# A change to a kernel

A Trainium2 kernel in raw Bass. Each change is traced through the code before it is run; then its result is given, and at the end why.

## The inputs

From the reference program:

~~~python
D_MODEL = 1024
BATCH = 1
SEQ = 512
DEPTH = 1
DEC_BATCH = 8
DEC_SEQ = 8
PAST_LEN = 2048
PAGE_SIZE = 128
N_HEADS = 8
N_KV = 2
HPG = N_HEADS // N_KV
HEAD_DIM = 64
ATTN_WIDTH = N_HEADS * HEAD_DIM
POOL_WIDTH = D_MODEL - ATTN_WIDTH
POOL_WINDOWS = (2, 4, 8, 16)
N_POOL_GROUPS = len(POOL_WINDOWS)
POOL_GROUP = POOL_WIDTH // N_POOL_GROUPS
POOL_HIST = max(POOL_WINDOWS) - 1
BLK = 64
N_SELECT = 16
WINDOW = 512
CMP_HIDDEN = 2 * HEAD_DIM
D_FF = 4 * D_MODEL
Q_BLOCK = 128
KV_WIDTH = N_KV * 2 * HEAD_DIM
PROJ_WIDTH = ATTN_WIDTH + 3 * KV_WIDTH + 3 * N_HEADS + POOL_WIDTH
SPLITS = (ATTN_WIDTH, ATTN_WIDTH + KV_WIDTH, ATTN_WIDTH + 2 * KV_WIDTH,
          ATTN_WIDTH + 3 * KV_WIDTH, ATTN_WIDTH + 3 * KV_WIDTH + 3 * N_HEADS)
BLOCKS_PER_PAGE = PAGE_SIZE // BLK
SCALE = HEAD_DIM ** -0.5
FORCE_SCORE = float(HPG + 1)
NORM_EPS = 1e-6
NEG = -1e30
kernel_name = "hymba_nsa_poolformer_decoder_step"
_drawn_inputs = setup_inputs
def setup_inputs(seed: int = 0) -> dict:
    key = jax.random.key(seed)
    ks = jax.random.split(key, 20)
    n_pages = PAST_LEN // PAGE_SIZE
    n_used = DEC_BATCH * n_pages
    n_pool = n_used + n_used // 4
    wk = min(WINDOW, PAST_LEN)
    nrm = lambda k, shape, scale=1.0: scale * jax.random.normal(k, shape, jnp.float32)
    page_table = jax.random.permutation(ks[0], n_pool)[:n_used].reshape(DEC_BATCH, n_pages).astype(jnp.int32)
    return {
        "x_prompt": nrm(ks[1], (BATCH, SEQ, D_MODEL)),
        "x_sample": nrm(ks[2], (DEC_BATCH, DEC_SEQ, D_MODEL)),
        "cache_cmp": nrm(ks[3], (DEPTH, n_pool, PAGE_SIZE, N_KV, 2, HEAD_DIM)),
        "cache_slc": nrm(ks[4], (DEPTH, n_pool, PAGE_SIZE, N_KV, 2, HEAD_DIM)),
        "state_win": nrm(ks[5], (DEPTH, DEC_BATCH, wk, N_KV, 2, HEAD_DIM)),
        "state_pool": nrm(ks[6], (DEPTH, DEC_BATCH, POOL_HIST, POOL_WIDTH)),
        "page_table": page_table,
        "g_attn": 1.0 + nrm(ks[7], (DEPTH, D_MODEL), 0.05),
        "w_in": nrm(ks[8], (DEPTH, D_MODEL, PROJ_WIDTH), D_MODEL ** -0.5),
        "cmp_pe": nrm(ks[9], (DEPTH, BLK, 2, HEAD_DIM), 0.1),
        "cmp_w1": nrm(ks[10], (DEPTH, 2, BLK, HEAD_DIM, CMP_HIDDEN), (BLK * HEAD_DIM) ** -0.5),
        "cmp_w2": nrm(ks[11], (DEPTH, 2, CMP_HIDDEN, HEAD_DIM), (2.0 / CMP_HIDDEN) ** 0.5),
        "w_pool": nrm(ks[12], (DEPTH, N_POOL_GROUPS, POOL_GROUP, POOL_GROUP), POOL_GROUP ** -0.5),
        "pool_scale": 1.0 + nrm(ks[13], (DEPTH, POOL_WIDTH), 0.1),
        "w_out": nrm(ks[14], (DEPTH, D_MODEL, D_MODEL), D_MODEL ** -0.5),
        "g_mlp": 1.0 + nrm(ks[15], (DEPTH, D_MODEL), 0.05),
        "w_up": nrm(ks[16], (DEPTH, D_MODEL, D_FF), D_MODEL ** -0.5),
        "w_down": nrm(ks[17], (DEPTH, D_FF, D_MODEL), D_FF ** -0.5),
        "g_final": 1.0 + nrm(ks[18], (D_MODEL,), 0.05),
    }
def setup_inputs(seed=0):
    import zlib
    import numpy as np
    out = dict(_drawn_inputs(seed))
    spreads = {}
    factors = {}
    for name, (base, spread) in spreads.items():
        noise = np.random.default_rng([zlib.crc32(name.encode()), seed]).standard_normal(out[name].shape)
        drawn = base * np.exp(spread * noise) if base else spread * noise
        out[name] = __import__('jax').numpy.asarray(drawn.astype(out[name].dtype))
    for name, factor in factors.items():
        out[name] = (out[name] * factor).astype(out[name].dtype)
    return out
~~~

## The kernel

This version passes the check below. Parts that the changes do not touch are left out, as marked.

~~~python
from contextlib import ExitStack
import concourse.bass as bass
from concourse import mybir
import numpy as np
ALU = mybir.AluOpType
ACT = mybir.ActivationFunctionType
AX = mybir.AxisListType
F32 = mybir.dt.float32
F32R = mybir.dt.float32r
BF16 = mybir.dt.bfloat16
I32 = mybir.dt.int32
U32 = mybir.dt.uint32
P = 128
D = 1024
KT_D = D // P
SEQ = 512
NB_SEQ = 8
DEC = 8
NS = NB_SEQ * DEC
TOK = SEQ + NS
HALF = TOK // 2
PTILES = SEQ // P
TILES = PTILES + 1
# ... lines 24 to 26 left out
HD = 64
NKV = 2
HPG = 4
# ... lines 30 to 32 left out
NBLK = PAST // BLK
# ... lines 34 to 51 left out
ROWW = GL0 + 24 - KV0
# ... lines 53 to 64 left out
def tables():
# ... lines 66 to 95 left out
    end = 64 * (np.arange(NBLK) + 1) - 1
# ... lines 97 to 101 left out
    pair = np.arange(NB_SEQ // 2)
# ... lines 103 to 121 left out
    at, out = 0, {}
# ... lines 123 to 128 left out
def view(v, *shape):
    if len(shape) == 1:
        return v
    names = "abcd"[:len(shape)]
    return v.rearrange(f"p ({' '.join(names)}) -> p {' '.join(names)}", **dict(zip(names, shape)))
LOW = KT_D * (ROWW + HPG * P)
# ... lines 135 to 140 left out
    at, out = start, {}
# ... lines 142 to 145 left out
def addresses():
    small, _ = tables()
    cw = columns(small)[1]
    core, low = stack(0, (("consts", cw), ("hT", KT_D * TOK), ("mixT", KT_D * TOK), ("small", 160), ("cols", 20),
                          ("zeros", 320), ("ones", P)))
    attention, zone = stack(low + LOW, (("rowsT", TILES * ROWW), ("qT", HPG * TOK), ("kT", 2 * TOK),
# ... lines 152 to 156 left out
    def sb(name, at, shape, dt=F32):
        return nc.alloc_sbuf_tensor_at(name, shape, dt, offset=SBUF0 + 4 * at)
    return sb
def place(nc, ctx, m):
    sb, a = placer(nc), addresses()
    small, _ = tables()
    m.ccols, cw = columns(small)
    m.consts = sb("consts", a["consts"], [P, cw])
    m.hT = sb("hT", a["hT"], [P, KT_D, TOK])
    m.mixT = sb("mixT", a["mixT"], [P, KT_D, TOK])
    m.small = sb("small", a["small"], [P, 160])
    m.cols = sb("cols", a["cols"], [P, 20])
# ... lines 169 to 174 stand in the diff
    m.banks = ctx.enter_context(nc.psum_tensor("banks", [P, 8, 512], F32))
    m.pb = [m.banks[:, i, :] for i in range(8)]
    pen = const(m, "pen").bitcast(BF16)
    m.pen_q = view(pen[:, 0:HPG * P], HPG, P)
    m.pen_k = pen[:, 512:1024]
    m.future, m.pick = view(pen[:, 1024:1280], 2, P), view(pen[:, 1280:1536], 2, P)
def place_project(nc, m):
    sb, a = placer(nc), addresses()
    low, zone = a["low"], a["zone"]
    m.x = sb("px", zone, [P, TILES, D])
    m.xh = sb("pxh", zone + 5120, [P, KT_D, TOK], F32R)
    m.xl = sb("pxl", a["mixT"], [P, KT_D, TOK], F32R)
# ... lines 187 to 190 left out
    slots = [zone + 19328] + [low + 2048 * s for s in range(3)]
# ... lines 192 to 201 left out
    m.rb = sb("prb", a["kT"], [P, TOK])
# ... lines 203 to 206 left out
def place_attention(nc, m):
    sb, a = placer(nc), addresses()
# ... lines 209 to 212 left out
    m.kT = sb("kT", a["kT"], [P, 2, TOK])
# ... lines 214 to 224 left out
    m.zone = sb("zone", a["zone"], [P, ZONE - LOW])
# ... lines 226 to 228 left out
    m.raw = [at(LOW, 2, CHUNKF), at(WORK + 5120, 2, CHUNKF)]
    m.w1 = [at(WORK + 5120 * s + 2 * CHUNKF, CHUNK_L, HID) for s in range(2)]
    z, low = a["zone"], a["low"]
# ... lines 232 to 255 left out
    m.sp = [at(w + 7744, 2720), m.rowsT[:, 0:4, :].rearrange("p a b -> p (a b)")[:, 0:2720]]
    a, n = m.ccols["pen"]
    m.skT = [m.kT[:, s, 0:SEQ] for s in range(2)] + m.spT[0:2] + [m.consts[:, a:a + 512], at(ZONE - 512, 512)]
    m.gt, m.eq = (m.qT[:, 2 * s:2 * s + 2, 0:SEQ].rearrange("p c (a b) -> p c a b", b=NBLK) for s in range(2))
def place_mlp(nc, m):
    sb, a = placer(nc), addresses()
# ... lines 262 to 274 stand in the diff
def bigconst(m, name):
    a, n = m.bcols[name]
# ... lines 277 to 283 left out
    at = (2 * n + e) * 4 + x
# ... lines 285 to 290 left out
def project(nc, m, sems, sem):
    pb = m.pb
# ... lines 293 to 302 left out
    xh_ready, xl_ready, wh_ready, wl_ready = sem("pxh_ready"), sem("pxl_ready"), sem("pwh_ready"), sem("pwl_ready")
    UNIT0 = 4
    rows_mm, ra_kept, rb_rows, unit_mm, tile_kept = (
# ... lines 306 to 310 left out
    sems.pool_kept, gate_step, idx_step = sem("pool_kept"), sem("gate_step"), sem("idx_step")
    pool_kept = sems.pool_kept
    sems.tile_kept, sems.ut_turned, sems.d_ready, sems.rows_b = tile_kept, ut_turned, d_ready, rb_rows
    sems.wl_ready, sems.states_out, sems.unit_mm = wl_ready, states_out, unit_mm
# ... lines 315 to 319 left out
    first = lambda i: 0 if i < PTILES else NS
# ... lines 321 to 328 left out
    def half(v, hf):
        return v[:, HALF * hf:HALF * hf + HALF]
    def on_sync(sp):
        sp.dma_start(m.consts[:, 0:P], m.c_small[:, 0:P]).then_inc(ident_in, 16)
# ... lines 333 to 335 left out
        for a, src in ((0, m.g_attn), (8, m.g_mlp), (16, m.pool_scale)):
            n = src.shape[1] // P
            sp.dma_start(m.colrows[a:a + n, :], src.rearrange("l (k p) -> (l k) p", p=P)).then_inc(cols_step, 16)
        wv = m.w_in_d[0].rearrange("(k p) n -> p k n", p=P)
        for c, (a, b) in enumerate(((KV0, KV0 + RA), (KV0 + RA, U0))):
# ... lines 341 to 343 left out
            if c == 0:
                sp.dma_start(m.consts[:, P:], m.c_small[:, P:]).then_inc(sems.const_in, 16)
# ... lines 346 to 354 left out
        sp.wait_ge(wl_ready, 4)
# ... lines 356 to 360 left out
        sp.wait_ge(wl_ready, UNIT0 + NU)
# ... lines 362 to 386 left out
    def on_gpsimd(pool):
# ... lines 388 to 392 left out
        pool.wait_ge(wl_ready, UNIT0 + 4)
        pool.wait_ge(sp_step, SP_TURNED)
        load_chunk(pool, m, sems, 0)
    def on_scalar(act):
        def square(i):
            act.activation(m.junk[first(i):P, :], m.x[first(i):P, i, :], ACT.Square,
                           accum_out=ss[first(i):P, i:i + 1]).then_inc(ss_ready, 1)
        def split_rows(c, h):
            act.wait_ge(rowsw_in[c][h], 16)
            act.activation(m.rows_h[c][:, 4 * h:4 * h + 4, :], m.rows_raw[c][:, 4 * h:4 * h + 4, :], ACT.Copy)\
               .then_inc(wh_ready, 1)
        def split_x(k):
            act.activation(m.xh[:, k, :], m.hT[:, k, :], ACT.Identity, scale=ga[:, k:k + 1]).then_inc(xh_ready, 1)
        def split_unit(u):
# ... lines 407 to 411 left out
            else:
                act.wait_ge(qw_in, 16)
                act.wait_ge(unit_mm, u - 3)
            act.activation(slot_unit(m.slot_h, u), raw_unit(u), ACT.Copy).then_inc(wh_ready, 1)
        def keep_rows(i):
            n, lo = rows(i), first(i)
            act.wait_ge(rows_mm, i + 1)
            src = pb[4 + i % 4]
            act.activation(m.rowsT[0:n, i, 0:KV], src[lo:P, 0:KV], ACT.Copy, scale=rstd[lo:P, i:i + 1])
            act.activation(m.rowsT[0:n, i, KV:2 * KV].rearrange("p (c g d) -> p g c d", c=2, g=NKV)[:, 0],
                           src[lo:P, KV:RA].rearrange("p (c d) -> p c d", c=2), ACT.Copy,
                           scale=rstd[lo:P, i:i + 1]).then_inc(ra_kept, 1)
# ... lines 424 to 464 left out
        for e, n in ((0, 4 * USAM), (1, 4 * USAM), (2, HIST)):
            act.wait_ge(ut_turned, e + 1)
            act.activation(m.utok[0:n, e, :], pb[5 + e][0:n, :], ACT.Copy).then_inc(ut_kept, 1)
# ... lines 468 to 473 left out
    def on_vector(dve):
# ... lines 475 to 488 left out
        def keep_rows(i):
            n, lo = rows(i), first(i)
            dve.wait_ge(rows_mm, TILES + i + 1)
            src, f = pb[4 + (TILES + i) % 4], rstd[lo:P, i:i + 1]
# ... lines 493 to 514 left out
        def mix(gi, steps):
            w = POOLW[gi]
            src, dst, other = m.uT[:, gi, :], m.pa, m.pbuf
            dve.wait_ge(tile_kept, gi + 1)
            s = 1
            while s < w:
# ... lines 521 to 525 left out
                src, dst, other = dst, other, dst
# ... lines 527 to 633 left out
    def on_tensor(pe):
        def project_rows(r):
# ... lines 636 to 643 left out
            for k in range(KT_D):
# ... lines 645 to 648 left out
                xh, xl = m.xh[:, k, t0:t0 + P], m.xl[:, k, t0:t0 + P]
                wh, wl = m.rows_h[c][:, k, :], m.rows_l[c][:, k, :]
# ... lines 651 to 654 left out
        def project_unit(u):
# ... lines 656 to 658 left out
            for k in range(KT_D):
                wh, wl = m.slot_h[u % 4][:, k, :], m.slot_l[u % 4][:, k, :]
# ... lines 661 to 666 left out
        for u in range(2 * TILES):
# ... lines 668 to 672 left out
            lo = first(i)
# ... lines 674 to 727 left out
    for hf in range(2):
# ... lines 729 to 737 left out
    pb = m.pb
# ... lines 739 to 961 left out
def prompt(nc, m, sems, sem):
    pb = m.pb
# ... lines 964 to 984 left out
    with nc.Block() as block:
# ... lines 986 to 1040 left out
            def sums(j, v):
                dve.wait_ge(scored, j * U + (v + 1))
                dve.tensor_reduce(nm(v), m.banks[:, 2 * (v % 2):2 * (v % 2) + 2, 0:width(v)], AX.X, ALU.min)\
                   .then_inc(smax, 1)
# ... lines 1045 to 1112 left out
        def _(pe):
            def scores(j, v):
                i, w = tile(v), width(v)
                bank = lambda g: pb[2 * (v % 2) + g]
# ... lines 1117 to 1130 left out
            def turn(j, v):
# ... lines 1132 to 1136 left out
                for g in range(2):
                    for k in range(n):
                        to = 64 * (n * g + k)
                        for h in range(2):
                            half = slice(64 * h, 64 * h + 64)
# ... lines 1142 to 1144 left out
            def values(j, u):
# ... lines 1146 to 1152 left out
                for k in range(i + 1):
                    for g in range(2):
                        last = pe.matmul(out(g), values_at(m, k, br)[:, HD * g:HD * g + HD],
                                         m.cpT[u % 2][:, :, 64 * ((i + 1) * g + k):64 * ((i + 1) * g + k) + 64],
                                         start=(br == 0 and k == 0), stop=False,
                                         skip_group_check=True)
# ... lines 1159 to 1191 left out
def sample(nc, m, sems, sem, ending):
    pb = m.pb
# ... lines 1194 to 1218 left out
    UN = 2 * X
# ... lines 1220 to 1228 left out
    def pack(eng, n, u):
# ... lines 1230 to 1237 left out
        dst = m.kst[(UN * n + u) % 3].rearrange("p (q g d) -> p q g d", g=NKV, d=HD)
        src = m.slot[2 * (n % 2) + e][:, x].rearrange("p q (g k) -> p q g k", g=NKV)[:, :, :, 0:HD]
# ... lines 1240 to 1336 left out
    def on_vector(dve):
# ... lines 1338 to 1384 left out
            dve.tensor_tensor(m.eq, m.eq, bigconst(m, "before").rearrange("p (c a b) -> p c a b", c=2, b=NBLK),
                              ALU.mult).then_inc(sel_step, 1)
# ... lines 1387 to 1412 left out
        for n in range(NPAIR + 1):
            if n < NPAIR:
# ... lines 1415 to 1420 left out
                dve.tensor_tensor_reduce(m.sp[n % 2][:, WIN0:WIN0 + WINDOW], bigconst(m, "s_win"), pb[4][:, :],
                                         1.0, -3e38, ALU.add, ALU.max, mx(n)[:, 5:6]).then_inc(win_summed, 1)
                for x in range(4):
# ... lines 1424 to 1426 left out
                    dve.tensor_tensor_reduce(m.sp[n % 2][:, a:a + 512], m.sp[n % 2][:, a:a + 512], pb[x][:, :],
                                             1.0, -3e38, ALU.add, ALU.max, mx(n)[:, x:x + 1]).then_inc(summed, 1)
# ... lines 1429 to 1447 left out
    def on_tensor(pe):
# ... lines 1449 to 1520 left out
        def values(n, i):
# ... lines 1522 to 1529 left out
            def out(e, g, r):
                return pb[4][rows_of(e, g), HD * r:HD * r + HD]
# ... lines 1532 to 1539 left out
            if i == X:
                for br in range(2):
                    for e, g in tiles:
                        pe.matmul(out(e, g, br), probs(m.spX[0:NS, :], P * br, e, g),
                                  values_at(m, PTILES, br, NS)[:, HD * g:HD * g + HD], start=False, stop=False,
                                  skip_group_check=True, tile_position=(0, 64 * e + 32 * g))
                for e, g in tiles:
                    last = pe.matmul(out(e, g, 2), probs(m.spX[0:NBLK, :], 2 * P, e, g),
                                     m.vc[:, 2 * n + e, HD * g:HD * g + HD], start=False, stop=True,
                                     skip_group_check=True, tile_position=(0, 64 * e + 32 * g))
# ... lines 1550 to 1577 left out
def load_w_out(eng, m, done, s, a, b):
    dst = m.raw_w[s][:, :, a:b]
    src = m.w_out[0][:, 512 * s + a:512 * s + b]
    for g in range(2):
        eng.dma_start(dst[HD * g:HD * g + HD, 0:HPG, :],
                      src[256 * g:256 * g + 256, :].rearrange("(j d) n -> d j n", d=HD)).then_inc(done, 16)
    eng.dma_start(dst[:, HPG:KT_D, :], src[512:D, :].rearrange("(k p) n -> p k n", p=P)).then_inc(done, 16)
def mlp(nc, m, sems, sem, ending):
    pb = m.pb
    ident = const(m, "ident")
    gf_in = sem("gf_in")
    xh_ready, xl_ready, wh_ready, wl_ready = sem("xh_ready"), sem("xl_ready"), sem("wh_ready"), sem("wl_ready")
    unit_mm, kept = sem("unit_mm"), sem("kept")
    sq_ready, sq_added, ssq_mm, var_ready, std_ready, rb_ready = (
        sem("sq_ready"), sem("sq_added"), sem("ssq_mm"), sem("m_var"), sem("m_std"), sem("rb_ready"))
    a_ready, ah_ready, al_ready = sem("a_ready"), sem("ah_ready"), sem("al_ready")
# ... lines 1594 to 1599 stand in the diff
    yv = lambda p: (m.small[:, 34:37], m.small[:, 32:34])[p]
    factor = lambda i: m.small[first(i):P, 32 + i:33 + i]
    first = lambda i: 0 if i < PTILES else NS
    tile = lambda i: slice(P * i, P * i + P) if i < PTILES else slice(TOK - P, TOK)
    W0 = 48
# ... lines 1605 to 1610 stand in the diff
    part_out = lambda p, r: pb[2 * (r % 2) + p][:, 0:(TOK - 2 * P, 2 * P)[p]]
    half = lambda v, hf: v[:, HALF * hf:HALF * hf + HALF]
    sqsum = m.relu[0]
    def wcols(t, k):
# ... lines 1615 to 1620 stand in the diff
        act.activation(wcols(m.wh, i), raw_cols(i), ACT.Copy).then_inc(wh_ready, 1)
    def split_low(dve, i, base):
        dve.wait_ge(wh_ready, base + (i + 1))
        dve.tensor_tensor(wcols(m.wl, i), raw_cols(i), wcols(m.wh, i).bitcast(F32), ALU.subtract)\
           .then_inc(wl_ready, 1)
    def low_mix(dve, c):
        k = MIX_ORDER[c]
        dve.wait_ge(xh_ready, c + 1)
        dve.tensor_tensor(m.xl[:, k, :], m.mixT[:, k, :], m.xh[:, k, :].bitcast(F32), ALU.subtract)\
           .then_inc(xl_ready, 1)
    def product(pe, i, k, xh, xl, first, end):
        w = (wcols(m.wh, i)[:, k, :], wcols(m.wl, i)[:, k, :])
        for part, (wi, x) in enumerate(((0, xh), (0, xl), (1, xh))):
            for hf in range(2):
                last = pe.matmul(out(i, hf), w[wi], half(x[:, k, :], hf), start=first and part == 0,
                                 stop=end and part == 2)
        return last
    def mix_scalar(act):
        for k in MIX_ORDER[:4]:
            act.activation(m.xh[:, k, :], m.mixT[:, k, :], ACT.Copy).then_inc(xh_ready, 1)
# ... lines 1641 to 1643 left out
    def early_scalar(act):
        act.wait_ge(sems.first_in, 48)
        act.activation(wcols(m.wh, 0), raw_cols(0), ACT.Copy).then_inc(wh_ready, 1)
    def early_vector(dve):
        split_low(dve, 0, 0)
    def early_tensor(pe):
        pe.wait_ge(wl_ready, 1)
        for c in range(4):
            pe.wait_ge(xl_ready, c + 1)
            product(pe, 0, MIX_ORDER[c], m.xh, m.xl, c == 0, False)
    ending.mix_scalar, ending.mix_vector = mix_scalar, mix_vector
    ending.scalar, ending.vector, ending.tensor = early_scalar, early_vector, early_tensor
    def on_sync(sp):
# ... lines 1657 to 1676 stand in the diff
                sp.dma_start(m.o_yp[0, P * i:P * i + P, :], m.y[:, i, :]).then_inc(y_out, 16)
            else:
# ... lines 1679 to 1681 left out
    def on_gpsimd(pool):
        for n in range(1, KT_D - 1):
            pool.wait_ge(sq_ready, n + 1)
# ... lines 1685 to 1690 stand in the diff
                if n > 1:
                    pool.wait_ge(sq_added, (KT_D - 2) * (p + 1) + n - 1)
                pool.tensor_tensor(sqsum[:, cols], sqsum[:, cols], m.sq[n % 2][:, cols], ALU.add)\
                    .then_inc(sq_added, 1)
    def on_scalar(act):
        def split(i, base=0, loaded=W0):
            split_high(act, i, loaded)
        act.wait_ge(ending.o_kept, NB_SEQ // 2)
        for k in MIX_ORDER[4:]:
            act.activation(m.xh[:, k, :], m.mixT[:, k, :], ACT.Copy).then_inc(xh_ready, 1)
        act.wait_ge(sems.ring_in[0], W0)
        split(1)
        split(2)
# ... lines 1704 to 1728 stand in the diff
                act.wait_ge(sq_added, (KT_D - 2) * (p + 1) + k - 2)
            cols = PARTS[p][1]
            act.activation((m.sq[k % 2] if k else sqsum)[:, cols], m.hT[:, k, cols], ACT.Square).then_inc(sq_ready, 1)
# ... lines 1732 to 1734 left out
        def scale(p, i):
            act.wait_ge(y_norm, 3 * p + Y_RSTD)
# ... lines 1737 to 1751 stand in the diff
                root(0)
            if i == 18:
                scale(0, 3)
        root(1)
        scale(1, 1)
    def on_vector(dve):
        def split(i, base=0):
            split_low(dve, i, base)
        for c in range(4, KT_D):
# ... lines 1761 to 1800 stand in the diff
            dve.wait_ge(y_turned, KT_D * p + k + 1)
            g = m.gfin[:, P * k:P * k + P]
            a, b = ((2, 4), (0, 2))[p]
            last = dve.tensor_tensor(m.y[:, a:b, P * k:P * k + P],
                                     pb[4 + 2 * (k % 2)][:, P * a:P * b].rearrange("p (i d) -> p i d", i=b - a),
                                     g.unsqueeze(1).broadcast_to([P, b - a, P]), ALU.mult)
# ... lines 1807 to 1809 left out
        def variance(p):
            a, b = ((2, 5), (0, 2))[p]
            dve.wait_ge(y_ssq, p + 1)
            dve.tensor_scalar(yv(p), pb[SSQ[p]][:, a:b], 1.0 / D, EPS, ALU.mult, ALU.add).then_inc(y_norm, 1)
# ... lines 1814 to 1816 left out
        def scale(p, i):
            dve.wait_ge(y_norm, 3 * p + Y_RSTD)
            dve.wait_ge(y_kept, KT_D * (p + 1))
# ... lines 1820 to 1841 stand in the diff
                variance(0)
            if i == 17:
                inverse(0)
            if i == 18:
                scale(0, 2)
            if i == 19:
                scale(0, 4)
# ... lines 1849 to 1851 left out
        scale(1, 0)
    def on_tensor(pe):
        for n in range(FIRST):
            pe.wait_ge(wl_ready, n + 1)
            if n >= 2:
                pe.wait_ge(kept, n - 1)
            for c, k in enumerate(MIX_ORDER):
                if n == 0 and c < 4:
                    continue
                if n == 0:
                    pe.wait_ge(xl_ready, c + 1)
                last = product(pe, n, k, m.xh, m.xl, c == 0, c == KT_D - 1)
            last.then_inc(unit_mm, 1)
        pe.wait_ge(sq_added, KT_D - 2)
        for hf in range(2):
            pe.matmul(pb[6 + hf][:, 0:HALF], m.ones[:, :], half(sqsum, hf), start=True, stop=False)
        pe.wait_ge(sq_ready, KT_D)
        for hf in range(2):
# ... lines 1870 to 1891 stand in the diff
                    between()
                if p == 0 and k == 0:
                    pe.wait_ge(al_ready, (NQ - 1) * 8 + kk + 1)
                wh, wl = wcols(m.wh, k)[:, kk, :], wcols(m.wl, k)[:, kk, :]
                for part, (w, x) in enumerate(((wh, m.ah), (wh, m.al), (wl, m.ah))):
                    last = pe.matmul(part_out(p, k), w, x[:, kk, cols], start=kk == 0 and part == 0,
                                     stop=kk == KT_D - 1 and part == 2)
            last.then_inc(unit_mm, 1)
        def turn(p, k):
            pe.wait_ge(kept, LAST + 8 * (p + 1) + k + 1)
# ... lines 1902 to 1907 left out
        def early_squares(p):
# ... lines 1909 to 1911 left out
            for i in PARTS[p][0]:
                pe.matmul(ssq[:, i:i + 1], sqsum[:, tile(i)], m.ones[:, 0:1], start=False, stop=False,
                          skip_group_check=True)
        def last_squares(p):
            pe.wait_ge(sq_ready, KT_D * (p + 2))
            for i in PARTS[p][0]:
                last = pe.matmul(pb[SSQ[p]][:, i:i + 1], m.sq[(KT_D - 1) % 2][:, tile(i)], m.ones[:, 0:1],
                                 start=False, stop=True, skip_group_check=True)
            last.then_inc(y_ssq, 1)
        def finish_first():
            turn(0, KT_D - 1)
# ... lines 1923 to 1935 stand in the diff
                          finish_first if (p, k) == (1, 0) else None)
# ... lines 1937 to 1941 left out
INPUTS = ["x_prompt", "x_sample", "cache_cmp", "cache_slc", "state_win", "state_pool", "page_table", "g_attn", "w_in",
          "cmp_pe", "cmp_w1", "cmp_w2", "w_pool", "pool_scale", "w_out", "g_mlp", "w_up", "w_down", "g_final"]
OUTPUTS = [("o_yp", (1, SEQ, D)), ("o_ys", (NB_SEQ, DEC, D)),
# ... lines 1945 to 1970 left out
def build(nc, m):
    with ExitStack() as ctx:
        place(nc, ctx, m)
        def sem(name):
            return ctx.enter_context(nc.semaphore(name))
        sems = Mem()
        sems.const_in, sems.wpool_in, sems.w2_in = sem("const_in"), sem("wpool_in"), sem("w2_in")
        sems.cleared = sem("cleared")
        sems.raw_in = [sem("raw_in0"), sem("raw_in1")]
        sems.slc_in = [[sem(f"slc_in{q}_{x}") for x in range(4)] for q in range(2)]
        sems.win_in = [sem("win_in0"), sem("win_in1")]
        sems.ring_in, sems.first_in = [sem("ring_in0"), sem("ring_in1")], sem("first_in")
# ... lines 1983 to 1985 left out
        sems.w1_in = [sem("w1_in0"), sem("w1_in1")]
# ... lines 1987 to 1991 left out
        last = mlp(nc, m, sems, sem, ending)
# ... lines 1993 to 2012 left out
~~~

## The check

Each version is built for the chip and then run in the instruction-level simulator with its race detector on. The run must end, and the outputs must be finite and agree with the reference within bounds. A version can fail by a data race, a semaphore race, a deadlock, NaN or inf, wrong values, a read of memory that it has not written, or a refusal by the build. The simulator fills memory that was never written with NaN and refuses most reads of bytes that still belong to an earlier tile. The race detector takes semaphore waits and drains, with what follows from them, as order. Queue order serves between TensorE's matmuls and transposes, except in the row-tile case below; on another engine it does not order a compute instruction's write after an earlier compute instruction's read, whatever the distance. It also counts as data races, when nothing orders them, two engines on one PSUM bank and 32-partition quadrant, reads included; two matmuls from different row tiles of one tiling mode into one bank and quadrant; and two Pool instructions in which different Q7 cores both read or both write the same 16 partitions, the cores being counted from each operand's start partition. A wait on an engine's compute instruction covers its earlier compute instructions. Most reads of SBUF or PSUM bytes last written under another tensor's name are refused, padding included.

## Change 1, to the kernel above

~~~diff
--- before.py
+++ after.py
@@ -169,6 +169,7 @@
     m.zeros = sb("zeros", a["zeros"], [1, 640], BF16)
     m.ones = sb("ones", a["ones"], [P, P])
     m.low = sb("low", a["low"], [P, LOW])
+    m.low_at = a["low"]
     m.raw_w = [view(m.low[:, 4096 * s:4096 * s + 4096], KT_D, 512) for s in range(2)]
     m.gfin = m.low[:, 8192:8192 + D]
     m.sq = [m.low[:, 9216 + TOK * s:9216 + TOK * (s + 1)] for s in range(2)]
@@ -262,13 +263,27 @@
     first, zone = a["rowsT"], a["zone"]
     work = zone + WORK - LOW
     m.xh, m.xl = sb("xh", a["qT"] - 4 * TOK, [P, KT_D, TOK], F32R), sb("xl", work + 1152, [P, KT_D, TOK], F32R)
-    slots = ((work + 7744, work + 8768), (first + 8312, zone + 9216), (work, work + 5760), (a["kT"], a["kT"] + 1024))
+    slots = ((work + 7744, work + 8768), (first + 8312, zone + 9216), (work, first), (a["kT"], a["kT"] + 1024))
     m.wh = [sb(f"wh{r}", at, [P, KT_D * P], F32R) for r, (at, _) in enumerate(slots)]
     m.wl = [sb(f"wl{r}", at, [P, KT_D * P], F32R) for r, (_, at) in enumerate(slots)]
     m.ah, m.al = sb("ah", zone, [P, KT_D, TOK], F32R), sb("al", zone + 4608, [P, KT_D, TOK], F32R)
     m.relu, m.act = [m.mixT[:, s, :] for s in range(2)], [m.mixT[:, 2 + s, :] for s in range(2)]
     m.var, m.rb = m.mixT[:, 4, :], m.mixT[:, 5, :]
-    m.y = sb("y", first, [P, TILES, D])
+    m.y = sb("y", first + 1024, [P, TILES, D])
+    spare, n = work + 5760, 4 * HALF
+    more = [m.low_at + 4096 + n * e for e in range(3)] + [spare, work + 9792, a["consts"] + P]
+    parts = [v.rearrange("p k t -> p (k t)")[:, n * e:n * e + n].rearrange("p (k t) -> p k t", k=4)
+             for v in (m.xh, m.xl) for e in range(4)]
+    parts += [sb(f"xop{e}", at, [P, 4, HALF], F32R)[:, :, :] for e, at in enumerate(more)]
+    m.xop_h, m.xop_l = parts[0:14:2], parts[1:14:2]
+    m.sums = [sb(f"wsum{e}", at, [P, 4, P])[:, :, :] for e, at in
+              enumerate((spare + n, a["consts"] + P + n, first + 1024, m.low_at + 4096 + 3 * n))]
+    m.xs, m.xt = sb("xs", zone, [P, 4, 4, HALF]), sb("xt", zone + 4 * n, [P, 4, 4, HALF])
+    blocks = [v for pair in zip(m.wh, m.wl) for v in pair][:7]
+    m.wop_h = [v[:, 0:512].rearrange("p (k n) -> p k n", k=4) for v in blocks]
+    m.wop_l = [v[:, 512:1024].rearrange("p (k n) -> p k n", k=4) for v in blocks]
+    m.raw_p = [view(m.low[:, 2048 * e:2048 * e + 2048], KT_D, 2 * P) for e in range(2)]
+    m.first_m = m.mixT[:, 6:8, :].rearrange("p a t -> p (a t)")
 def const(m, name):
     a, n = m.ccols[name]
     return m.consts[:, a:a + n]
@@ -1594,6 +1609,14 @@
     y_turned, y_kept, y_ssq, y_norm = sem("y_turned"), sem("y_kept"), sem("y_ssq"), sem("y_norm")
     y_done = [sem("y_done_dve"), sem("y_done_act")]
     Y_VAR, Y_STD, Y_RSTD = 1, 2, 3
+    c_kept, u_read, s_ready = sem("m_c_kept"), sem("m_u_read"), sem("m_s_ready")
+    XS22, XS21, XHI = 12, 17, (13, 18, 19, 20, 21, 22, 23)
+    XS1, T1, T2, XLO, T3, T4 = 10, 11, 12, 13, 5, 6
+    J = 7
+    PER_Q, PAIRS = 36, 4
+    SUM_OF = {4: 0, 1: 1, 3: 2, 6: 3}
+    BANK = (0, 1, 0, 1, 2, 1, 2)
+    temps = [m.first_m[:, HALF * e:HALF * e + HALF] for e in range(4)]
     PARTS = (((2, 3, 4), slice(2 * P, TOK)), ((0, 1), slice(0, 2 * P)))
     y_out = sem("y_out")
     g_mlp = m.cols[:, 8:16]
@@ -1605,6 +1628,7 @@
     NQ, UQ = 4, 16
     FIRST = KT_D
     LAST = FIRST + (NQ - 1) * UQ
+    LAST_W = FIRST + (NQ - 1) * PER_Q
     SSQ = (0, 2)
     MIX_ORDER = [4, 5, 6, 7, 0, 1, 2, 3]
     out = lambda r, hf: pb[2 * (r % 2) + hf][:, 0:HALF]
@@ -1615,6 +1639,43 @@
         return t[k % 4].rearrange("p (k n) -> p k n", k=KT_D)
     def raw_cols(n):
         return m.raw_w[(n // 4) % 2][:, :, P * (n % 4):P * (n % 4) + P]
+    def block(t, a, h):
+        return t[:, 4 * h:4 * h + 4, P * (1 - a):P * (2 - a)]
+    def operand(p, j):
+        raw = m.raw_p[p % 2]
+        if j in SUM_OF:
+            return m.sums[SUM_OF[j]]
+        return {0: block(raw, 0, 0), 2: block(raw, 0, 1), 5: block(raw, 1, 1)}[j]
+    def loaded_tile(q, t):
+        return W0 + 16 * (t // 2 + 1) + q * 64
+    def hi(act, q, p, j, first=False):
+        act.wait_ge(unit_mm, q * PER_Q + (5 + j // 2 if p == 0 else FIRST + J * (p - 1) + j + 1))
+        if j in SUM_OF:
+            act.wait_ge(s_ready, q * 16 + (4 * p + SUM_OF[j] + 1 + 2 * (not first)))
+        else:
+            act.wait_ge(sems.ring_in[p % 2], loaded_tile(q, p))
+        act.activation(m.wop_h[j], operand(p, j), ACT.Copy, scale=-1.0 if j == 5 else 1.0).then_inc(wh_ready, 1)
+    def lo(dve, q, p, j):
+        dve.wait_ge(wh_ready, q * PER_Q + (FIRST + J * p + j + 1))
+        if j == 5:
+            dve.scalar_tensor_tensor(out=m.wop_l[j], in0=operand(p, j), scalar=-1.0, in1=m.wop_h[j].bitcast(F32),
+                                     op0=ALU.mult, op1=ALU.subtract).then_inc(wl_ready, 1)
+        else:
+            dve.tensor_tensor(m.wop_l[j], operand(p, j), m.wop_h[j].bitcast(F32), ALU.subtract).then_inc(wl_ready, 1)
+    def down_cols(i):
+        return m.raw_p[(i // 2) % 2][:, :, P * (i % 2):P * (i % 2) + P]
+    def down_high(act, q, i):
+        if i < 4:
+            act.wait_ge(unit_mm, q * PER_Q + (FIRST + J * (PAIRS - 1) + (2, 4, 6, 7)[i]))
+        else:
+            act.wait_ge(unit_mm, q * PER_Q + (FIRST + J * PAIRS + i - 3))
+        if i % 2 == 0:
+            act.wait_ge(sems.ring_in[(i // 2) % 2], loaded_tile(q, PAIRS + i // 2))
+        act.activation(wcols(m.wh, i), down_cols(i), ACT.Copy).then_inc(wh_ready, 1)
+    def down_low(dve, q, i):
+        dve.wait_ge(wh_ready, q * PER_Q + (FIRST + J * PAIRS + i + 1))
+        dve.tensor_tensor(wcols(m.wl, i), down_cols(i), wcols(m.wh, i).bitcast(F32), ALU.subtract)\
+           .then_inc(wl_ready, 1)
     def split_high(act, i, loaded):
         if i % 4 == 0:
             act.wait_ge(sems.ring_in[(i // 4) % 2], loaded + 16 * (i // 8))
@@ -1657,20 +1718,20 @@
         sp.wait_ge(wl_ready, 2)
         load_w_out(sp, m, sems.ring_in[1], 1, 0, 512)
         sp.dma_start(m.gfin, m.g_final.rearrange("(o d) -> o d", o=1).broadcast_to([P, D])).then_inc(gf_in, 16)
-        for q in range(NQ):
-            for down in range(2):
-                for s in range(2):
-                    t = 2 + 4 * q + 2 * down + s
-                    sp.wait_ge(wl_ready, 4 * (t - 1))
-                    if down:
-                        src = m.w_down[0][1024 * q:1024 * q + 1024, 512 * s:512 * s + 512]
-                    else:
-                        src = m.w_up[0][:, 1024 * q + 512 * s:1024 * q + 512 * s + 512]
-                    sp.dma_start(m.raw_w[s], src.rearrange("(k p) n -> p k n", p=P)).then_inc(sems.ring_in[s], 16)
-        for s in range(2):
-            sp.wait_ge(wl_ready, LAST + 16 - 4 * (1 - s))
-            sp.dma_start(m.raw_w[s], m.w_down[0][1024 * (NQ - 1):1024 * NQ, 512 * s:512 * s + 512]
-                         .rearrange("(k p) n -> p k n", p=P)).then_inc(sems.ring_in[s], 16)
+        def end(t):
+            q, at = (t // 8, t % 8) if t < 8 * NQ else (NQ - 1, t - 8 * (NQ - 1))
+            return FIRST + PER_Q * q + (J * (at + 1) if at < PAIRS else J * PAIRS + 2 * (at - PAIRS + 1))
+        for t in range(8 * NQ + 4):
+            q, at = (t // 8, t % 8) if t < 8 * NQ else (NQ - 1, t - 8 * (NQ - 1))
+            sp.wait_ge(wl_ready, end(t - 2) if t >= 2 else 4)
+            if t < 2:
+                sp.wait_ge(sems.ring_in[t], W0)
+            if at < PAIRS:
+                src = m.w_up[0][:, 1024 * q + 256 * at:1024 * q + 256 * at + 256]
+            else:
+                d = (at - PAIRS) % 4
+                src = m.w_down[0][1024 * q:1024 * q + 1024, 256 * d:256 * d + 256]
+            sp.dma_start(m.raw_p[t % 2], src.rearrange("(k p) n -> p k n", p=P)).then_inc(sems.ring_in[t % 2], 16)
         for i, done, count in ((2, 0, 1), (3, 1, 1), (4, 0, 2), (0, 0, 3), (1, 1, 2)):
             sp.wait_ge(y_done[done], count)
             if i < PTILES:
@@ -1685,6 +1746,35 @@
             if n > 1:
                 pool.wait_ge(sq_added, n - 1)
             pool.tensor_tensor(sqsum, sqsum, m.sq[n % 2], ALU.add).then_inc(sq_added, 1)
+        def sums(q, p):
+            t, raw = q * PAIRS + p, m.raw_p[p % 2]
+            done = 4 * t + 2 * (t > 0)
+            a11, a12, a21, a22 = (block(raw, 0, 0), block(raw, 0, 1), block(raw, 1, 0), block(raw, 1, 1))
+            s1, s2, s3, s4 = m.sums
+            def free(j):
+                if t:
+                    at = t - 1
+                    pool.wait_ge(wl_ready, FIRST + PER_Q * (at // PAIRS) + J * (at % PAIRS) + j + 1)
+            pool.wait_ge(sems.ring_in[p % 2], loaded_tile(q, p))
+            free(4)
+            pool.tensor_tensor(s1, a21, a22, ALU.add).then_inc(s_ready, 1)
+            pool.wait_ge(s_ready, done + 1)
+            pool.tensor_tensor(s2, s1, a11, ALU.subtract).then_inc(s_ready, 1)
+            pool.tensor_tensor(s3, a11, a21, ALU.subtract).then_inc(s_ready, 1)
+            free(6)
+            if t == 0:
+                pool.wait_ge(wl_ready, FIRST)
+            pool.wait_ge(s_ready, done + 2)
+            pool.tensor_tensor(s4, a12, s2, ALU.subtract).then_inc(s_ready, 1)
+        sums(0, 0)
+        pool.wait_ge(xh_ready, XS22)
+        pool.wait_ge(xl_ready, XS1)
+        pool.tensor_tensor(m.xt[:, 2], m.xs[:, 3], m.xs[:, 1], ALU.subtract).then_inc(s_ready, 1)
+        pool.wait_ge(xh_ready, XS21)
+        pool.wait_ge(xl_ready, T2)
+        pool.tensor_tensor(m.xt[:, 3], m.xt[:, 1], m.xs[:, 2], ALU.subtract).then_inc(s_ready, 1)
+        for t in range(1, NQ * PAIRS):
+            sums(t // PAIRS, t % PAIRS)
         for p, (_, cols) in enumerate(PARTS):
             for n in range(1, KT_D - 1):
                 pool.wait_ge(sq_ready, KT_D * (p + 1) + n + 1)
@@ -1704,25 +1794,71 @@
         for n in range(FIRST):
             if n:
                 act.wait_ge(unit_mm, n)
-            split(n + 3)
+            if n + 3 < FIRST:
+                split(n + 3)
             act.wait_ge(kept, n + 1)
             if n >= 3:
                 act.wait_ge(sq_added, n - 2)
             act.activation(m.sq[n % 2] if n else sqsum, m.hT[:, n, :], ACT.Square).then_inc(sq_ready, 1)
-        for k in range(KT_D):
-            act.activation(m.xh[:, k, :], m.hT[:, k, :], ACT.Identity, scale=g_mlp[:, k:k + 1])\
+            if n == 5:
+                hi(act, 0, 0, 0, True)
+        for k in range(4, KT_D):
+            act.activation(m.xs[:, 3, k - 4, :], half(m.hT[:, k, :], 1), ACT.Identity, scale=g_mlp[:, k:k + 1])\
                .then_inc(xh_ready, 1)
+        act.wait_ge(xl_ready, XS1 - 1)
+        act.activation(m.xop_h[0], m.xs[:, 0], ACT.Copy).then_inc(xh_ready, 1)
+        for k in range(4, KT_D):
+            act.activation(m.xs[:, 2, k - 4, :], half(m.hT[:, k, :], 0), ACT.Identity, scale=g_mlp[:, k:k + 1])\
+               .then_inc(xh_ready, 1)
+        hi(act, 0, 0, 1, True)
+        act.wait_ge(xl_ready, T2)
+        act.activation(m.xop_h[1], m.xt[:, 1], ACT.Copy).then_inc(xh_ready, 1)
+        hi(act, 0, 0, 2, True)
+        act.wait_ge(xh_ready, XS21)
+        act.activation(m.xop_h[2], m.xs[:, 2], ACT.Copy).then_inc(xh_ready, 1)
         act.wait_ge(var_ready, 1)
         act.activation(m.rb, m.var, ACT.Sqrt).then_inc(std_ready, 1)
+        hi(act, 0, 0, 3, True)
+        act.wait_ge(s_ready, T3)
+        act.activation(m.xop_h[3], m.xt[:, 2], ACT.Copy).then_inc(xh_ready, 1)
+        hi(act, 0, 0, 4, True)
+        act.activation(m.xop_h[4], m.xt[:, 0], ACT.Copy).then_inc(xh_ready, 1)
+        hi(act, 0, 0, 5, True)
+        act.wait_ge(s_ready, T4)
+        act.activation(m.xop_h[5], m.xt[:, 3], ACT.Copy).then_inc(xh_ready, 1)
+        act.activation(m.xop_h[6], m.xs[:, 3], ACT.Copy).then_inc(xh_ready, 1)
         def activate(q, i):
             n, f = q * UQ + (FIRST + i), q * 8 + i
             act.wait_ge(kept, n + 1)
             act.activation(m.act[i % 2], m.relu[i % 2], ACT.Square).then_inc(a_ready, 1)
             act.wait_ge(a_ready, f + 1)
             act.activation(m.ah[:, i, :], m.act[i % 2], ACT.Copy).then_inc(ah_ready, 1)
-        def split_next(q, i):
-            act.wait_ge(unit_mm, q * UQ + (FIRST + i))
-            split(i + 3, q * UQ + FIRST, q * 32 + (W0 + 16))
+        def up(q, p):
+            if p == 0:
+                hi(act, q, 0, 6)
+            else:
+                activate(q, 2 * p - 2)
+            act.wait_ge(unit_mm, q * PER_Q + (FIRST + J * p + 1))
+            if p >= 2:
+                act.wait_ge(kept, q * UQ + (FIRST + 2 * p - 2))
+            act.activation(temps[p % 2], pb[3 * (p % 2)][:, 0:HALF], ACT.Copy).then_inc(c_kept, 1)
+            if p:
+                activate(q, 2 * p - 1)
+            if p < PAIRS - 1:
+                for j in range(J):
+                    hi(act, q, p + 1, j)
+            else:
+                for i in range(3):
+                    down_high(act, q, i)
+        def down(q, i, more):
+            if i == 0:
+                activate(q, 6)
+                activate(q, 7)
+            if i + 3 < 8 or more == "pass":
+                down_high(act, q, i + 3)
+            if more == "next" and i >= 5:
+                for j in range(2 * (i - 5), 2 * (i - 5) + 2):
+                    hi(act, q + 1, 0, j)
         def square(p, k):
             act.wait_ge(kept, LAST + 8 * (p + 1) + k + 1)
             if k >= 3:
@@ -1737,15 +1873,14 @@
             act.wait_ge(y_kept, KT_D * (p + 1))
             act.activation(m.y[:, i, :], m.y[:, i, :], ACT.Copy, scale=factor(i)).then_inc(y_done[1], 1)
         with act.Fori(0, NQ - 1) as q:
-            for i in range(UQ):
-                if i < 8:
-                    activate(q, i)
-                split_next(q, i)
-        for i in range(UQ + 8):
-            if i < 8:
-                activate(NQ - 1, i)
-            if i + 3 < UQ + 8:
-                split_next(NQ - 1, i)
+            for p in range(PAIRS):
+                up(q, p)
+            for i in range(8):
+                down(q, i, "next")
+        for p in range(PAIRS):
+            up(NQ - 1, p)
+        for i in range(8, UQ + 8):
+            down(NQ - 1, i - 8, "pass" if i + 3 < UQ + 8 else "")
             if i >= 8:
                 square((i - 8) // 8, i % 8)
             if i == 17:
@@ -1761,40 +1896,107 @@
             low_mix(dve, c)
         split(1)
         for n in range(FIRST):
-            split(n + 2)
+            if n + 2 < FIRST:
+                split(n + 2)
             dve.wait_ge(unit_mm, n + 1)
             for hf in range(2):
                 last = dve.tensor_tensor(half(m.hT[:, n, :], hf), out(n, hf), half(m.hT[:, n, :], hf), ALU.add)
             last.then_inc(kept, 1)
-        for n in range(FIRST):
-            dve.wait_ge(xh_ready, KT_D + n + 1)
-            dve.scalar_tensor_tensor(out=m.xl[:, n, :], in0=m.hT[:, n, :], scalar=g_mlp[:, n:n + 1],
-                                     in1=m.xh[:, n, :].bitcast(F32), op0=ALU.mult, op1=ALU.subtract)\
+            if n == 6:
+                lo(dve, 0, 0, 0)
+        gains = lambda h: g_mlp[:, 4 * h:4 * h + 4].unsqueeze(2).broadcast_to([P, 4, HALF])
+        dve.wait_ge(kept, FIRST)
+        for e in range(2):
+            dve.tensor_tensor(m.xs[:, e], m.hT[:, 0:4, HALF * e:HALF * e + HALF], gains(0), ALU.mult)\
                .then_inc(xl_ready, 1)
+        dve.wait_ge(xl_ready, XS1)
+        dve.tensor_tensor(m.xt[:, 0], m.xs[:, 1], m.xs[:, 0], ALU.subtract).then_inc(xl_ready, 1)
+        def low_x(j, x):
+            dve.wait_ge(xh_ready, XHI[j])
+            dve.tensor_tensor(m.xop_l[j], x, m.xop_h[j].bitcast(F32), ALU.subtract).then_inc(xl_ready, 1)
+        dve.wait_ge(xl_ready, T1)
+        dve.wait_ge(xh_ready, XS22)
+        dve.tensor_tensor(m.xt[:, 1], m.xs[:, 3], m.xt[:, 0], ALU.subtract).then_inc(xl_ready, 1)
+        low_x(0, m.xs[:, 0])
+        lo(dve, 0, 0, 1)
+        dve.wait_ge(xl_ready, T2)
+        low_x(1, m.xt[:, 1])
+        lo(dve, 0, 0, 2)
+        low_x(2, m.xs[:, 2])
         dve.wait_ge(ssq_mm, 1)
         for hf in range(2):
             last = dve.tensor_scalar(half(m.var, hf), pb[6 + hf][:, 0:HALF], 1.0 / D, EPS, ALU.mult, ALU.add)
         last.then_inc(var_ready, 1)
+        lo(dve, 0, 0, 3)
+        low_x(3, m.xt[:, 2])
         dve.wait_ge(std_ready, 1)
         dve.reciprocal(m.rb, m.rb).then_inc(rb_ready, 1)
+        lo(dve, 0, 0, 4)
+        low_x(4, m.xt[:, 0])
+        lo(dve, 0, 0, 5)
+        low_x(5, m.xt[:, 3])
+        low_x(6, m.xs[:, 3])
         dve.wait_ge(rb_ready, 1)
-        def unit(q, i):
-            dve.wait_ge(unit_mm, q * UQ + (FIRST + i) + 1)
-            for hf in range(2):
-                if i < 8:
-                    op = dve.scalar_tensor_tensor(out=half(m.relu[i % 2], hf), in0=out(i, hf), scalar=0.0,
-                                                  in1=half(m.rb, hf), op0=ALU.max, op1=ALU.mult)
-                else:
-                    h = half(m.hT[:, i - 8, :], hf)
-                    op = dve.tensor_tensor(h, out(i, hf), h, ALU.add)
-            op.then_inc(kept, 1)
         def low_act(q, i):
             dve.wait_ge(ah_ready, q * 8 + (i + 1))
             dve.tensor_tensor(m.al[:, i, :], m.act[i % 2], m.ah[:, i, :].bitcast(F32), ALU.subtract)\
                .then_inc(al_ready, 1)
+        def up(q, p):
+            bank = [pb[3 * (p % 2) + e][:, 0:HALF] for e in range(3)]
+            c1, u2, u3 = temps[p % 2], temps[2], temps[3]
+            rb0, rb1 = half(m.rb, 0), half(m.rb, 1)
+            even, odd = m.relu
+            ready = lambda j: dve.wait_ge(unit_mm, q * PER_Q + (FIRST + J * p + j + 1))
+            def relu(dst, src, rb):
+                return dve.scalar_tensor_tensor(out=dst, in0=src, scalar=0.0, in1=rb, op0=ALU.max, op1=ALU.mult)
+            def ahead(*js):
+                for j in js:
+                    if p < PAIRS - 1:
+                        lo(dve, q, p + 1, j)
+            if p:
+                low_act(q, 2 * p - 2)
+                low_act(q, 2 * p - 1)
+            ready(1)
+            dve.wait_ge(c_kept, q * PAIRS + (p + 1))
+            dve.tensor_tensor(u2, bank[1], c1, ALU.add).then_inc(u_read, 1)
+            if p == 0:
+                lo(dve, q, 0, 6)
+            ahead(0)
+            ready(2)
+            relu(half(odd, 0), bank[0], rb0)
+            ahead(1)
+            ready(3)
+            dve.tensor_tensor(u3, bank[1], c1, ALU.add).then_inc(u_read, 1)
+            ahead(2)
+            ready(4)
+            dve.wait_ge(u_read, q * 20 + (5 * p + 2))
+            dve.tensor_tensor(half(even, 1), bank[2], u3, ALU.add).then_inc(u_read, 1)
+            dve.wait_ge(u_read, q * 20 + (5 * p + 3))
+            relu(half(even, 1), half(even, 1), rb1)
+            ahead(3)
+            if p == PAIRS - 1:
+                down_low(dve, q, 0)
+            ready(5)
+            dve.tensor_tensor(half(even, 0), bank[1], c1, ALU.add).then_inc(u_read, 1)
+            dve.wait_ge(u_read, q * 20 + (5 * p + 4))
+            relu(half(even, 0), half(even, 0), rb0).then_inc(kept, 1)
+            ahead(4, 5)
+            if p == PAIRS - 1:
+                down_low(dve, q, 1)
+            ready(6)
+            dve.tensor_tensor(half(odd, 1), bank[2], u2, ALU.add).then_inc(u_read, 1)
+            dve.wait_ge(u_read, q * 20 + (5 * p + 5))
+            relu(half(odd, 1), half(odd, 1), rb1).then_inc(kept, 1)
+            ahead(6)
+        def down_unit(q, i):
+            dve.wait_ge(unit_mm, q * PER_Q + (FIRST + J * PAIRS + i + 1))
+            for hf in range(2):
+                h = half(m.hT[:, i, :], hf)
+                op = dve.tensor_tensor(h, out(i, hf), h, ALU.add)
+            op.then_inc(kept, 1)
         def part_unit(p, k):
             cols = PARTS[p][1]
-            dve.wait_ge(unit_mm, LAST + 8 * (p + 1) + k + 1)
+            dve.wait_ge(unit_mm, LAST_W + J * PAIRS + 8 * p + k + 1)
             h = m.hT[:, k, cols]
             dve.tensor_tensor(h, part_out(p, k), h, ALU.add).then_inc(kept, 1)
         def keep_turned(p, k):
@@ -1820,22 +2022,29 @@
             dve.tensor_scalar(m.y[first(i):P, i, :], m.y[first(i):P, i, :], factor(i), None, ALU.mult)\
                .then_inc(y_done[0], 1)
         with dve.Fori(0, NQ - 1) as q:
-            for i in range(UQ):
-                unit(q, i)
-                split(i + 2, q * UQ + FIRST)
-                if i < 8:
-                    low_act(q, i)
+            for p in range(PAIRS):
+                up(q, p)
+            for i in range(8):
+                if i == 0:
+                    low_act(q, 6)
+                    low_act(q, 7)
+                if i + 2 < 8:
+                    down_low(dve, q, i + 2)
+                down_unit(q, i)
+                if i >= 5:
+                    for j in range(2 * (i - 5), 2 * (i - 5) + 2):
+                        lo(dve, q + 1, 0, j)
         dve.wait_ge(gf_in, 16)
-        for i in range(UQ + 8):
+        for p in range(PAIRS):
+            up(NQ - 1, p)
+        for i in range(8, UQ + 8):
             p, k = (i - 8) // 8, i % 8
-            if i < 8:
-                unit(NQ - 1, i)
-            else:
-                part_unit(p, k)
+            if i == 8:
+                low_act(NQ - 1, 6)
+                low_act(NQ - 1, 7)
             if i + 2 < UQ + 8:
-                split(i + 2, LAST)
-            if i < 8:
-                low_act(NQ - 1, i)
+                down_low(dve, NQ - 1, i - 6)
+            part_unit(p, k)
             if i >= 9:
                 keep_turned((i - 9) // 8, (i - 9) % 8)
             if i == 16:
@@ -1870,22 +2079,43 @@
             last = pe.matmul(pb[6 + hf][:, 0:HALF], m.ones[:, :], half(m.sq[(KT_D - 1) % 2], hf), start=False,
                              stop=True)
         last.then_inc(ssq_mm, 1)
-        def unit(q, s, r, down, first_use, between=None):
-            n = q * UQ + s * 4 + (FIRST + 8 * down + r)
-            pe.wait_ge(wl_ready, n + 1)
-            pe.wait_ge(kept, n - 1)
+        def up(q, p, first=False):
+            s = 3 * (p % 2)
+            if p:
+                pe.wait_ge(kept, q * UQ + (FIRST + 2 * p - 2))
+            else:
+                pe.wait_ge(kept, q * UQ + (FIRST - 1))
+            for j in range(J):
+                pe.wait_ge(wl_ready, q * PER_Q + (FIRST + J * p + j + 1))
+                if first:
+                    pe.wait_ge(xl_ready, XLO + j)
+                if j == 2:
+                    pe.wait_ge(c_kept, q * PAIRS + (p + 1))
+                if j == 3:
+                    pe.wait_ge(u_read, q * 20 + (5 * p + 1))
+                if j == 4 and p == 0:
+                    pe.wait_ge(kept, q * UQ + FIRST)
+                if j == 5:
+                    pe.wait_ge(u_read, q * 20 + (5 * p + 2))
+                if j == 6:
+                    pe.wait_ge(u_read, q * 20 + (5 * p + 3))
+                for k in range(4):
+                    for part, (w, x) in enumerate(((m.wop_h, m.xop_h), (m.wop_h, m.xop_l), (m.wop_l, m.xop_h))):
+                        last = pe.matmul(pb[s + BANK[j]][:, 0:HALF], w[j][:, k, :], x[j][:, k, :],
+                                         start=j in (0, 1, 4) and k == 0 and part == 0, stop=k == 3 and part == 2,
+                                         skip_group_check=True)
+                last.then_inc(unit_mm, 1)
+        def unit(q, s, r):
+            pe.wait_ge(wl_ready, q * PER_Q + s * 4 + (FIRST + J * PAIRS + r + 1))
+            pe.wait_ge(kept, q * UQ + s * 4 + (FIRST + 7 + r))
             for k in range(KT_D):
-                if k == 4 and between:
-                    between()
-                if first_use and not down:
-                    pe.wait_ge(xl_ready, KT_D + k + 1)
-                if first_use and down:
+                if r == 0:
                     pe.wait_ge(al_ready, q * 8 + (k + 1))
-                last = product(pe, r, k, m.ah if down else m.xh, m.al if down else m.xl, k == 0, k == KT_D - 1)
+                last = product(pe, r, k, m.ah, m.al, k == 0, k == KT_D - 1)
             last.then_inc(unit_mm, 1)
         def part_unit(p, k, between=None):
             n, cols = LAST + 8 * (p + 1) + k, PARTS[p][1]
-            pe.wait_ge(wl_ready, n + 1)
+            pe.wait_ge(wl_ready, LAST_W + J * PAIRS + 8 * p + k + 1)
             pe.wait_ge(kept, n - 1)
             for kk in range(KT_D):
                 if kk == 4 + 2 * (k == KT_D - 1) and between:
@@ -1923,13 +2153,13 @@
             early_squares(0)
             last_squares(0)
         with pe.Fori(0, NQ - 1) as q:
-            for down in range(2):
-                with pe.Fori(0, 2) as s:
-                    for r in range(4):
-                        unit(q, s, r, down, r == 0)
-        with pe.Fori(0, 2) as s:
-            for r in range(4):
-                unit(NQ - 1, s, r, 0, r == 0)
+            for p in range(PAIRS):
+                up(q, p, p == 0)
+            with pe.Fori(0, 2) as s:
+                for r in range(4):
+                    unit(q, s, r)
+        for p in range(PAIRS):
+            up(NQ - 1, p)
         for p in range(2):
             for k in range(KT_D):
                 part_unit(p, k, (lambda: early_squares(1)) if (p, k) == (1, KT_D - 1) else
~~~

### Trace

**Step 1. Hunks in order.**
- `place`: records `m.low_at`.
- `place_mlp`: moves `wl[2]` to `first` and `y` to `first+1024`. Adds xop tensors, four sums, `xs`/`xt`, half-slot weight blocks, `raw_p` and temps in mixT 6:8.
- `mlp` head: adds semaphores `m_c_kept`, `m_u_read`, `m_s_ready` and the constants. Adds helpers `hi`, `lo`, `down_high`, `down_low`.
- SP: 36 loads of 256 columns, on `ring_in[t%2]`.
- Pool: block sums and two x sums.
- ACT: x operands, c1 copy, new split order.
- DVE: x operands, combination of products, down split order.
- PE: seven products per pair in banks 0-2 or 3-5; down units renumbered.

**Step 2. Algebra.** Is the seven-product scheme right? Let A = W blocks (row 0 is the odd unit, since `block` takes columns `P*(1-a)`) and B = x blocks.
- s1=A21+A22, s2=s1-A11, s3=A11-A21, s4=A12-s2. xt0=B12-B11, xt1=B22-xt0, xt2=B22-B12, xt3=xt1-B21.
- Bank 0: A11·B11, copied to c1, then +A12·B21 gives C11, written to `half(odd, 0)`.
- Bank 1: s2·xt1, u2 adds c1; +s3·xt2, u3 adds c1; -A22·xt3, plus c1, gives C21 in `half(even, 0)`.
- Bank 2: s1·xt0, plus u3, gives C22; +s4·B22, plus u2, gives C12.

These are the Winograd identities. The minus sign is in `hi` (scale -1.0) and in `lo` (multiply by -1, then subtract).

**Step 3. PSUM bits.** `start` is set only for j in (0,1,4) at k==0, part 0, which is each bank's first product. Later products find the bits set and add. Bank 0 is not restarted before j=2, bank 1 not before 3 and 5, bank 2 not before 6.

**Step 4. Bank hand-over.**
- j=2 waits `c_kept` p+1. j=3 waits u_read 5p+1 (u2), j=5 waits 5p+2 (u3), j=6 waits 5p+3. The five `u_read` increments come in exactly that order, and 20 per q matches.
- p=0, q=0: kept 7 frees banks 0 and 1 (unit 6), kept 8 before j=4 frees bank 2 (unit 7).
- p=1 waits kept 8, freeing bank 3. p=2 waits 10, p=3 waits 12.
- Down unit 0 waits 15: banks 0,1 belonged to p=2, kept at 14. Unit 1 waits 16 before banks 2,3; unit 2 waits 17.
- Tail: the first part unit has n=64 and waits 63, bank 0; the next waits 64, bank 2.

No two engines share a bank unordered here.

**Step 5. Weight slots.** Seven blocks are wh0, wl0, ..., wh3. `hi` at p=0 waits 5+j//2: slot 0 is last used by unit 4 (count 5), slot 3 by unit 7 (count 8). For p≥1, block j waits the same j of the previous pair. `down_high` waits 2,4,6,7 of pair 3 for i<4, then i-3. In the last pass i reaches 15 and waits unit 11, its slot's owner.

**Step 6. Order of counts.** ACT: hi 0 at n==5, hi 1-5, hi 6 in `up(0)`, seven per next pair, down 0-2 in p=3, 3-7 in `down`, then hi 0-5 of q+1. DVE's lows run in that same order, ending with `ahead(6)`, down 0,1, then i+2. Total 28+8=36 per q; `LAST_W`=116 and part units start at 145.

**Step 7. Loads.** ring 0 starts at 48 and tile (q,t) needs 48+16(t//2+1)+64q. t=0 waits wl 4, which retires all of raw_w[0], including the half used as raw_p[1]. t=2 waits end(0)=15, the seventh low. Pool's reads precede the lows of j=1,3,4,6 through `s_ready`. Extra tiles 32-35 match down indices 8-15. Each ring has only one load outstanding, as t<2 waits W0.

**Step 8. Pool.** Counts: tile 0 gives 1-4, xt2 5, xt3 6, matching T3 and T4; tile t starts at 4t+2, and `hi` adds 2. j=6 at tile 0 waits 6, later than required but met. Reuse: `free(4)` covers readers of s1-s3, `free(6)` covers s4. Pool's own read of s2 by s4 is covered by the next tile's wait for 4t+3. The first s4 lies in raw_w[1] and waits wl 8.

**Step 9. x operand counts.** xh: 8, xs3 to 12, xop_h0 13, xs2 to 17, then 18-23. xl: xs0 9, xs1 10, xt0 11, xt1 12, lows 13-19. PE waits XLO+j. The first write of mix xh is after xl 9, which follows DVE's wait for unit_mm 8.

**Step 10. Reused buffers.** Does `ah` overwrite `xs` too soon? ACT waits kept 9, after every `low_x`, and had waited T4 for Pool. `al` over `xt` waits `ah_ready`, which carries the same chain. Are temps safe? c1 at p=2 waits kept 10; u2's last read is waited by DVE itself at 5p+5, u3's at 5p+3. `relu` halves at p+1 follow both `low_act` calls, whose `ah_ready` puts ACT's Square before. `act[i%2]` is rewritten only after kept i, which follows `low_act(i-2)`.

**Step 11. Deadlock.** First trip: ACT hi 6 needs unit 8 and s4; c1 needs j0; DVE u2 needs j1 and c1, then low 6, then low (1,0), whose hi follows c1. The Pool sum for tile 1 needs its own load and, of the lows, none after low 6. Middle p=2: `low_act` 2,3 need ACT `activate` 2,3 around j0, whose low was made in the previous pair. Last p=3: down_low 0 needs unit j1, down_low 1 needs j3, both already passed. At the start DVE waits `ssq_mm` after lows 1,2, while ACT hi 3 comes after `var_ready`. No cycle.

**Step 12. Placement.** rowsT is 3960 wide and xh begins at first+1656, so sums[2] (1024..1536) and wl2 (0..1024) are clear of it. y ends at 6144, under kT at 6264. low holds three xops and a sum up to 8064, below gfin. work: xl ends at 5760, xop 6912, sum 7424, wh0 8768, wl0 9792, xop 10944. The zone's end and the width of consts (1792 columns needed) are in left-out lines. Ident stays in columns 0:P. sp[1]'s old reads precede wl2 by `o_kept`.

**Step 13. Builder forms.** `W0 + 16 * ... + q * 64` puts an integer before a loop value; the printed lines show no rule against it. Operands are SBUF for Pool, and DVE takes one PSUM input each time.

**Step 14. Weighing.** No fault is found in counts, banks or algebra. The riskiest new access is product 6 adding into bank 2 while DVE reads it, closed by `pe.wait_ge(u_read, q * 20 + (5 * p + 3))`. The unseen extents of consts and zone remain as risk. The forecast is a pass.

Verdict before the run: it passes the check (chance of passing: 77 in 100).

### Result

The version passed the check.

## Why change 1 passed

A near version failed with a semaphore race:

~~~text
SemaphoreRace: Activation (I-5292) waits for semaphore $117 ring_in1 >= 48, which can be met by SP (I-4629) (incremented it to 16), SP (I-4630) (incremented it to 32), SP (I-4631) (incremented it to 48) and also by SP (I-4630) (incremented it to 32), SP (I-4631) (incremented it to 48), SP (I-4636) (incremented it to 64): on hardware the wait may pass after either.
~~~

From that version to this one:

~~~diff
--- before.py
+++ after.py
@@ -1725,4 +1725,6 @@
             q, at = (t // 8, t % 8) if t < 8 * NQ else (NQ - 1, t - 8 * (NQ - 1))
             sp.wait_ge(wl_ready, end(t - 2) if t >= 2 else 4)
+            if t < 2:
+                sp.wait_ge(sems.ring_in[t], W0)
             if at < PAIRS:
                 src = m.w_up[0][:, 1024 * q + 256 * at:1024 * q + 256 * at + 256]
@@ -1850,6 +1852,7 @@
                     down_high(act, q, i)
         def down(q, i, more):
-            if i < 2:
-                activate(q, 6 + i)
+            if i == 0:
+                activate(q, 6)
+                activate(q, 7)
             if i + 3 < 8 or more == "pass":
                 down_high(act, q, i + 3)
@@ -2023,6 +2026,7 @@
                 up(q, p)
             for i in range(8):
-                if i < 2:
-                    low_act(q, 6 + i)
+                if i == 0:
+                    low_act(q, 6)
+                    low_act(q, 7)
                 if i + 2 < 8:
                     down_low(dve, q, i + 2)
@@ -2036,6 +2040,7 @@
         for i in range(8, UQ + 8):
             p, k = (i - 8) // 8, i % 8
-            if i < 10:
-                low_act(NQ - 1, i - 2)
+            if i == 8:
+                low_act(NQ - 1, 6)
+                low_act(NQ - 1, 7)
             if i + 2 < UQ + 8:
                 down_low(dve, NQ - 1, i - 6)
~~~

The version holds because the w_out load on `ring_in[1]` is complete before the next load can add to that semaphore. `load_w_out` gives three increments of 16, to 48. The old ring load waited `4 * (t - 1)`, which is 8 for ring 1, so all four units of `raw_w[1]` had been split after ACT's wait for 48. Now t=1 writes `raw_p[1]`, the second half of `raw_w[0]`, and its `wl_ready` wait is only 4. That frees the bytes but shows nothing about ring 1. `sp.wait_ge(sems.ring_in[t], W0)` supplies the missing order.

The near version lacks that line. Its message lists I-4636 reaching 64 as an alternative to the three increments to 48, so ACT's wait could pass with one w_out part missing. The rule comes from the message, and the Trainium skill's DMA page states the same danger for DMAs that share a semaphore.

The other differing lines close a deadlock (not run). PE's first down unit waits `al_ready` up to 8, but DVE issued `low_act` 7 only after `down_unit(q, 0)`, which waits for that same unit. Now both `low_act` calls come first, and `activate(q, 7)` moves beside `activate(q, 6)`.

The trace in hindsight. The forecast was right. Step 7 decided it: "Each ring has only one load outstanding, as t<2 waits W0", though it did not spell out that `wl_ready` 4 orders only ring 0. Step 11 found no cycle but never tested PE's `al_ready` 8 against `low_act(q, 7)` and `down_unit(q, 0)`, the place where the near version would lock. Step 12 left the extents of consts and zone open, and its `o_kept` claim rests on left-out lines. Step 13 guessed at loop-value arithmetic. The pass settles these for the build and simulator, not for the chip.

To carry over. When a buffer is cut into different slots while its load semaphores stay, check that each new load is ordered after every wait on its own semaphore that does not count it, or after the loads which that wait counts, not only after the readers of the bytes it overwrites.
